# A change to a kernel

A Trainium2 kernel in Tile for eight cores. Each change is traced through the code before it is run; then its result is given, and at the end why.

## The inputs

From the reference program:

~~~python
D_MODEL = 1024
BATCH = 1
SEQ = 1024
DEPTH = 2
N_MIXERS = 2
N_A_LAYERS = (DEPTH + 1) // 2
N_B_LAYERS = DEPTH // 2
CHUNK = 128
GATE_WIDTH = D_MODEL
GATE_GROUPS = 8
GATE_GROUP_DIM = GATE_WIDTH // GATE_GROUPS
WINDOW_DILATIONS = ((128, 1), (512, 4), (2048, 16))
N_DIL_GROUPS = len(WINDOW_DILATIONS)
ATT_HEADS = 8
HEAD_DIM = 64
ATT_WIDTH = ATT_HEADS * HEAD_DIM
N_BUCKETS = 32
MAX_EXACT = N_BUCKETS // 2
REL_MAX_DISTANCE = max(w for w, _ in WINDOW_DILATIONS)
D_FF = 4 * D_MODEL
EPS = 1e-6
NEG_INF = -1e30
kernel_name = "interleaved_gmlp_dilated_attention_trunk"
_drawn_inputs = setup_float32
def setup_float32(seed: int = 0) -> dict:
    key = jax.random.key(0)
    ks = jax.random.split(key, 16)
    f32 = jnp.float32
    nrm = lambda k, shape, s: jax.random.normal(k, shape, f32) * s
    qkv_cols = 3 * N_DIL_GROUPS * ATT_HEADS * HEAD_DIM
    return {
        "x": jax.random.normal(ks[0], (BATCH, SEQ, D_MODEL), f32),
        "mix_norm_g": 1.0 + nrm(ks[1], (DEPTH, D_MODEL), 0.05),
        "mlp_norm_g": 1.0 + nrm(ks[2], (DEPTH, D_MODEL), 0.05),
        "final_norm_g": 1.0 + nrm(ks[3], (D_MODEL,), 0.05),
        "a_w_in": nrm(ks[4], (N_A_LAYERS, D_MODEL, 2 * GATE_WIDTH), D_MODEL ** -0.5),
        "a_ln_g": 1.0 + nrm(ks[5], (N_A_LAYERS, GATE_WIDTH), 0.05),
        "a_ln_b": nrm(ks[6], (N_A_LAYERS, GATE_WIDTH), 0.02),
        "a_w_s": nrm(ks[7], (N_A_LAYERS, GATE_GROUPS, CHUNK, CHUNK), CHUNK ** -0.5),
        "a_b_s": 1.0 + nrm(ks[8], (N_A_LAYERS, GATE_GROUPS, CHUNK), 0.1),
        "a_w_out": nrm(ks[9], (N_A_LAYERS, GATE_WIDTH, D_MODEL), GATE_WIDTH ** -0.5),
        "b_w_qkv": nrm(ks[10], (N_B_LAYERS, D_MODEL, qkv_cols), D_MODEL ** -0.5),
        "b_w_out": nrm(ks[11], (N_B_LAYERS, ATT_WIDTH, D_MODEL), ATT_WIDTH ** -0.5),
        "rel_bias": nrm(ks[12], (N_BUCKETS, N_DIL_GROUPS * ATT_HEADS), 0.5),
        "w_up": nrm(ks[13], (DEPTH, D_MODEL, D_FF), D_MODEL ** -0.5),
        "w_down": nrm(ks[14], (DEPTH, D_FF, D_MODEL), D_FF ** -0.5),
    }
def setup_float32(seed=0):
    import zlib
    import numpy as np
    out = dict(_drawn_inputs(seed))
    spreads = {}
    factors = {'a_ln_g': 2.7, 'a_ln_b': 6.621}
    for name, (base, spread) in spreads.items():
        noise = np.random.default_rng([zlib.crc32(name.encode()), seed]).standard_normal(out[name].shape)
        drawn = base * np.exp(spread * noise) if base else spread * noise
        out[name] = __import__('jax').numpy.asarray(drawn.astype(out[name].dtype))
    for name, factor in factors.items():
        out[name] = (out[name] * factor).astype(out[name].dtype)
    return out
def setup_inputs():
    return {k: jnp.asarray(v).astype(jnp.bfloat16) for k, v in setup_float32(0).items()}
~~~

## The kernel

This version passes the check below.

~~~python
import contextlib
import math
import ml_dtypes
import numpy as np
from concourse import bass, mybir
from concourse.libnrt import PhysicalAddress
from concourse.kernels.custom_comms.operand import DstId, remote_transfer
BF = mybir.dt.bfloat16
F32 = mybir.dt.float32
I32 = mybir.dt.int32
ACTF = mybir.ActivationFunctionType
ALU = mybir.AluOpType
AX = mybir.AxisListType
POOL = mybir.EngineType.Pool
GROUP = [list(range(8))]
D = 1024
EPS = 1e-6
NEG = -1e30
L0 = L1 = L2 = 383
def input_shard_spec():
    pair = ("core_a", "core_b")
    return {
        "x": (None, pair, None),
        "a_ln_g": (None, "hbm"),
        "a_ln_b": (None, "hbm"),
        "a_w_s": (None, "hbm", None, None),
        "a_b_s": (None, "hbm", None),
        "a_w_out": (None, "hbm", None),
        "w_up": (None, None, "hbm"),
        "w_down": (None, "hbm", None),
    }
def _bucket(dist):
    dist = np.asarray(dist)
    nf = np.maximum(dist, 1).astype(np.float32)
    large = 16 + (np.log(nf / 16) / math.log(2048 / 16) * 16).astype(np.int32)
    return np.where(dist < 16, dist, np.minimum(large, 31))
def _consts():
    c = np.zeros((128, 4, 128), np.float32)
    c[:, 0] = np.eye(128)
    for r in range(4):
        for k in range(32):
            t = 4 * k + r
            p = 32 * r + k
            c[127 - t, 1, p] = 1.0
            c[32 * r + 31 - k, 2, p] = 1.0
            c[p, 3, : t + 1] = 1.0
    n = L0 + L1 + L2
    hot = np.zeros((32, n), np.float32)
    neg = np.full((1, n), NEG, np.float32)
    def put(col, dist):
        hot[int(_bucket(np.array([dist]))[0]), col] = 1.0
        neg[0, col] = 0.0
    for i in range(L0):
        if 0 <= 255 - i <= 128:
            put(i, 255 - i)
    for i in range(L1):
        d = 255 - i
        if 0 <= d <= 128:
            put(L0 + i, 4 * d)
        if d >= 0 and d % 4 == 0:
            put(L0 + L1 + i, 4 * d)
    b = ml_dtypes.bfloat16
    return c.reshape(128, 512).astype(b), hot.astype(b), neg.astype(b)
def kernel(tc, ins, outs):
    nc = tc.nc
    PE, DVE, ACT, SP, GP = nc.tensor, nc.vector, nc.scalar, nc.sync, nc.gpsimd
    cpack, hot, neg = _consts()
    cpack_d = nc.inline_tensor(cpack, name="k_cpack")
    hot_d = nc.inline_tensor(hot, name="k_hot")
    neg_d = nc.inline_tensor(neg, name="k_neg")
    pid = nc.sync.partition_id()
    par = pid % 2
    def dep(later, earlier):
        tc.add_manual_dep(
            later.ins,
            earlier.ins.name,
            mybir.DependencyInfo(mybir.DependencyClass.Sync, mybir.DependencyReason.DATA),
            reason="queue order",
        )
    def after(later, earlier):
        tc.add_manual_dep(
            later.ins,
            earlier.ins.name,
            mybir.DependencyInfo(mybir.DependencyClass.NoSync, mybir.DependencyReason.DATA),
            reason="engine order",
        )
    class InOrder:
        def __init__(self, eng):
            self.eng, self.prev = eng, None
        def __getattr__(self, name):
            call = getattr(self.eng, name)
            def issue(*args, **kw):
                i = call(*args, **kw)
                if self.prev is not None:
                    after(i, self.prev)
                self.prev = i
                return i
            return issue
    with contextlib.ExitStack() as st:
        cp = st.enter_context(tc.sbuf_pool(name="cp", bufs=1))
        wp = st.enter_context(tc.sbuf_pool(name="wp", bufs=20))
        dp = st.enter_context(tc.tile_pool(name="dp", bufs=1, space=bass.MemoryType.DRAM))
        ps = st.enter_context(tc.psum_pool(name="ps", bufs=4))
        pst = contextlib.ExitStack()
        pb_ = [pst.enter_context(tc.psum_pool(name="pac0", bufs=4))]
        cur = [cp]
        def sb(shape, dt, name, tag=None, bufs=None):
            return cur[0].tile(shape, dt, name=name, tag=tag or name, bufs=bufs)
        def keep(shape, dt, name, tag=None, bufs=None):
            return cp.tile(shape, dt, name=name, tag=tag or name, bufs=bufs)
        def mm(shape=(128, 512), dt=F32):
            return ps.tile(list(shape), dt, name="mm", tag="mm", bufs=4)
        def acc():
            return pb_[0].tile([128, 1024], F32, name="acc", tag="acc", bufs=2)
        def acs():
            return [pb_[0].tile([128, 512], F32, name="ac", tag="ac", bufs=4) for _ in range(2)]
        def tr(shape):
            return mm(shape, BF)
        ones = keep([128, 128], BF, "ones")
        DVE.memset(ones[:], 1.0)
        epsc = keep([128, 1], F32, "epsc")
        DVE.memset(epsc[:], EPS)
        zt = keep([128, 512], BF, "zt")
        DVE.memset(zt[:], 0.0)
        def fill(n):
            for _ in range(n):
                PE.matmul(mm()[:], zt[:, 0:128], zt[:], start=True, stop=True)
        warm = keep([128, 1], F32, "warm")
        ACT.activation(warm[:], epsc[:], ACTF.Sqrt)
        fill(10)
        hO, rO, gO = ([keep([128, 512], F32, f"hO{f}") for f in range(2)], [keep([128, 1], F32, f"rO{f}") for f in range(2)], [keep([128, 512], BF, f"gO{f}") for f in range(2)])
        for f in range(2):
            for z in (hO[f], rO[f], gO[f]):
                GP.memset(z[:], 0.0)
        stA = contextlib.ExitStack()
        cur[0] = stA.enter_context(tc.sbuf_pool(name="pa", bufs=1))
        cpk = keep([128, 4, 128], BF, "cpk")
        ACT.dma_start(out=cpk[:], in_=cpack_d[:, :].rearrange("p (a f) -> p a f", a=4))
        ident, permA, permB, tril = (cpk[:, i, :] for i in range(4))
        gn = sb([32, 128], BF, "gn")
        ACT.dma_start(out=gn[0:16], in_=ins["mix_norm_g"].rearrange("l (kt p) -> (l kt) p", p=128))
        ACT.dma_start(out=gn[16:32], in_=ins["mlp_norm_g"].rearrange("l (kt p) -> (l kt) p", p=128))
        x16 = [sb([128, D], BF, f"x16_{s}") for s in range(2)]
        xv = ins["x"][0].rearrange("(c kk r) d -> c r kk d", c=2, r=4)
        for s in range(2):
            c = par if s == 0 else 1 - par
            SP.dma_start(out=x16[s][:], in_=xv[bass.ds(c, 1)])
        stream = []
        def piece(out, in_, depth=3):
            d = SP.dma_start(out=out, in_=in_)
            stream.append(d)
            if depth and len(stream) > depth:
                dep(d, stream[-1 - depth])
            return d
        def chunk(t, src, depth=3):
            n = t.shape[1] // 2
            a = piece(t[:, 0:n], src[:, 0:n], depth)
            piece(t[:, n : 2 * n], src[:, n : 2 * n], depth)
            return a
        wuv = ins["a_w_in"][0].rearrange("(kt p) f -> p kt f", p=128)
        wv = [wp.tile([128, 4, 512], BF, name="w", tag="w") for _ in range(2)]
        wu = [wp.tile([128, 4, 512], BF, name="w", tag="w") for _ in range(2)]
        for i in range(2):
            SP.dma_start(out=wv[i][:], in_=wuv[:, 4 * i : 4 * i + 4, bass.ds(par * 512 + 1024, 512)])
        for i in range(2):
            SP.dma_start(out=wu[i][:], in_=wuv[:, 4 * i : 4 * i + 4, bass.ds(par * 512, 512)])
        def bcast(t, row, n, eng):
            eng.dma_start(out=t[:], in_=bass.AP(row.tensor, row.offset, [[0, 128], [1, n]]))
        wsn = sb([128, 4, 128], BF, "wsn")
        wsv = ins["a_w_s"][0].rearrange("g (kk r) s -> r kk g s", r=4)
        for r in range(4):
            SP.dma_start(out=wsn[32 * r : 32 * r + 32], in_=wsv[r])
        bsr = sb([128, 4, 128], BF, "bsr")
        GP.memset(bsr[:], 0.0)
        SP.dma_start(out=bsr[0:1], in_=ins["a_b_s"][:, :, :])
        lng = sb([128, 512], BF, "lng")
        lnb = sb([128, 512], BF, "lnb")
        bcast(lng, ins["a_ln_g"][0], 512, SP)
        bcast(lnb, ins["a_ln_b"][0], 512, SP)
        wo_d = ins["a_w_out"][0].rearrange("(ct p) n -> p ct n", p=128)
        wo = [wp.tile([128, 2, 1024], BF, name="w", tag="w") for _ in range(2)]
        hold_wo = [chunk(wo[i], wo_d[:, 2 * i : 2 * i + 2, :]) for i in range(2)][1]
        def load_up(layer, depth=3):
            up_d = ins["w_up"][layer].rearrange("(kt p) f -> p kt f", p=128)
            up = [wp.tile([128, 8, 256], BF, name="w", tag="w") for _ in range(8)]
            parts = [chunk(up[c], up_d[:, :, 256 * c : 256 * c + 256], depth) for c in range(8)]
            return up, parts
        def load_dn(layer, depth=3):
            dn_d = ins["w_down"][layer].rearrange("(m p) n -> p m n", p=128)
            dn = [wp.tile([128, 2, 1024], BF, name="w", tag="w") for _ in range(8)]
            parts = [chunk(dn[c], dn_d[:, 2 * c : 2 * c + 2, :], depth) for c in range(8)]
            return dn, parts
        up0, parts = load_up(0)
        hold_up0 = parts[3]
        hots = keep([32, L0 + L1 + L2], BF, "hots")
        negs = keep([1, L0 + L1 + L2], BF, "negs")
        rel = keep([32, 3], BF, "rel")
        SP.dma_start(out=hots[:], in_=hot_d[:, :])
        SP.dma_start(out=negs[:], in_=neg_d[:, :])
        SP.dma_start(out=rel[:], in_=ins["rel_bias"].rearrange("b (g h) -> b g h", h=8)[:, :, bass.ds(pid, 1)].rearrange("b g h -> b (g h)"), allow_slow_non_contiguous=True)
        dn0, parts = load_dn(0)
        fdn0 = parts[0]
        uid = [0]
        junk = keep([128, D], BF, "junk")
        def small(n=1, name="sm"):
            uid[0] += 1
            return keep([128, n], F32, f"{name}{uid[0]}")
        def sumsq(src, p0, p1, out):
            n = src.shape[-1]
            ACT.activation(junk[p0:p1, 0:n], src, ACTF.Square, scale=1.0 / 32.0, accum_out=out)
        def rstd_act(ms, p0, p1):
            r = small()
            ACT.activation(r[p0:p1], ms, ACTF.Sqrt, bias=epsc[p0:p1])
            DVE.reciprocal(r[p0:p1], r[p0:p1])
            return r
        def rstd_dve(cols, dve=DVE):
            n = len(cols)
            a, x, t = small(n), small(n), small(n)
            for i, m in enumerate(cols):
                dve.tensor_scalar(a[:, i : i + 1], m, EPS, 256.0, ALU.add, ALU.mult)
            for i in range(n):
                dve.tensor_scalar(x[:, i : i + 1].bitcast(I32), a[:, i : i + 1].bitcast(I32), -0.5, 0x5F3759DF, ALU.mult, ALU.add)
            for c in (3.0, 12.0):
                for i in range(n):
                    X, T = x[:, i : i + 1], t[:, i : i + 1]
                    dve.scalar_tensor_tensor(T, X, a[:, i : i + 1], X, ALU.mult, ALU.mult)
                for i in range(n):
                    X, T = x[:, i : i + 1], t[:, i : i + 1]
                    dve.scalar_tensor_tensor(X, T, c, X, ALU.subtract, ALU.mult)
            return x
        def pair_move(cc, sem, moves):
            for arm in tc.SwitchCoreId([POOL], n=128):
                pd = PhysicalAddress.from_phys(int(arm) ^ 1)
                to = DstId(rid=arm.pa.rid, pnc=pd.pnc)
                w = 16 // len(moves)
                cc.remote_dma_fused(
                    [
                        remote_transfer(
                            dst_ids=[to],
                            dma_engine_mask=((1 << w) - 1) << (w * i),
                            remote_sem=sem.sem,
                            src=s,
                            dst=d,
                        )
                        for i, (s, d) in enumerate(moves)
                    ]
                )
        def pair_send(moves):
            dsts = [d for _, d in moves]
            with tc.collective(replica_groups=GROUP, shared_outs=dsts, sems=1, alternate_barrier_sems=True) as cc:
                pair_move(cc, cc.sems[0], moves)
                return cc.wait_inc(cc.sems[0], 16, acquire=dsts)
        def pair_send2(moves):
            dsts = [d for _, d in moves]
            with tc.collective(replica_groups=GROUP, shared_outs=dsts, sems=len(moves), alternate_barrier_sems=True) as cc:
                for i, m in enumerate(moves):
                    pair_move(cc, cc.sems[i], [m])
                return [cc.wait_inc(cc.sems[i], 16, acquire=[d]) for i, d in enumerate(dsts)]
        def chip_send(dst, src, **kw):
            with tc.collective(replica_groups=GROUP, shared_outs=[dst], sems=1, alternate_barrier_sems=True) as cc:
                inc = cc.remote_dma_broadcast_einops(dst, src, remote_sem=cc.sems[0], **kw)
                return cc.wait_inc(cc.sems[0], inc, acquire=[dst])
        gT = keep([128, 32], F32, "gT")
        t = tr([128, 32])
        PE.transpose(t[:], gn[:], ident[0:32, 0:32])
        DVE.tensor_copy(gT[:], t[:])
        def gcol(which, half=None):
            c0 = 8 * which + (4 * half if half is not None else 0)
            n = 4 if half is not None else 8
            return gT[:, c0 : c0 + n].unsqueeze(2).broadcast_to([128, n, 128])
        def to_feat(src, which, half, dst):
            t = tr([128, 4, 128])
            for k in range(4):
                kt = 4 * half + k
                PE.transpose(t[:, k, :], src[:, 128 * kt : 128 * kt + 128], ident)
            return DVE.tensor_tensor(dst, t[:], gcol(which, half), ALU.mult)
        yta = sb([128, 2, 8, 128], BF, "yta")
        stats = sb([128, 4, 6], F32, "stats")
        vg = [sb([128, 512], BF, f"vg{s}") for s in range(2)]
        ra = []
        for s in range(2):
            ss = small()
            sumsq(x16[s][:], 0, 128, ss[:])
            ra.append(rstd_act(ss[:], 0, 128))
        ys_ = [keep([128, D], BF, f"ya{s}", "y", 2) for s in range(2)]
        pv = [mm(), mm()]
        def vproj(s, kts):
            for kt in kts:
                PE.matmul(pv[s][:], yta[:, s, kt, :], wv[kt // 4][:, kt % 4, :], start=kt == 0, stop=kt == 7)
        y = ys_[0]
        DVE.tensor_scalar(y[:], x16[0][:], ra[0][:], None, ALU.mult)
        to_feat(y, 0, 0, yta[:, 0, 0:4])
        t = tr([128, 4, 128])
        for k in range(4):
            PE.transpose(t[:, k, :], y[:, 512 + 128 * k : 640 + 128 * k], ident)
        for k in range(4):
            ACT.mul(yta[:, 0, 4 + k], t[:, k, :], gT[:, 4 + k : 5 + k])
        y = ys_[1]
        DVE.tensor_scalar(y[:], x16[1][:], ra[1][:], None, ALU.mult)
        vproj(0, range(0, 4))
        to_feat(y, 0, 0, yta[:, 1, 0:4])
        vproj(0, range(4, 8))
        lastev = to_feat(y, 0, 1, yta[:, 1, 4:8])
        vproj(1, range(8))
        P, V, A = InOrder(PE), InOrder(DVE), InOrder(ACT)
        for s in range(2):
            A.activation(vg[s][:], pv[s][:], ACTF.Gelu)
            bst = V.bn_stats(stats[:, s, :], vg[s][:])
        pair_send([(stats[:, 0:2], stats[:, 2:4])])
        wsm = sb([128, 4, 128], BF, "wsm")
        for g in range(4):
            w_ = V.tensor_tensor(wsm[:, g, :].rearrange("p (r kk) -> p r kk", r=4), wsn[:, g, :].rearrange("p (kk r) -> p r kk", r=4), tril.rearrange("p (kk r) -> p r kk", r=4), ALU.mult)
        wst = sb([128, 4, 128], BF, "wst")
        ut = sb([128, 4, 2, 128], BF, "ut")
        pu = [mm([128, 2, 2, 128]) for _ in range(2)]
        def uproj(ct):
            first = None
            for kt in range(8):
                last = P.matmul(pu[ct // 2][:, ct % 2], wu[kt // 4][:, kt % 4, 128 * ct : 128 * ct + 128], yta[:, :, kt, :], start=kt == 0, stop=kt == 7)
                first = first or last
            return first, last
        def gate(c2):
            cs = slice(2 * c2, 2 * c2 + 2)
            return A.activation(ut[:, cs], pu[c2][:], ACTF.Gelu)
        uproj(0)
        uproj(1)
        gate(0)
        u2, l2 = uproj(2)
        t = tr([128, 4, 128])
        for g in range(4):
            x_ = P.transpose(t[:, g, :], wsm[:, g, :], ident)
        A.copy(wst[:], t[:])
        u3, l3 = uproj(3)
        gate(1)
        def hs(nh):
            return slice(512 * nh, 512 * nh + 512)
        pt = [sb([128, 4, 128], BF, f"pt{s}") for s in range(2)]
        h = keep([128, D], F32, "h")
        h16 = keep([128, D], BF, "h16")
        aown = acs()
        mix = [mm([128, 4, 128]) for _ in range(2)]
        mv = small(4, "mv").rearrange("p (s c) -> p s c", s=2)
        bag = V.bn_aggr(mv[:, 1, :], stats[:, 1:3, :])
        dep(hold_wo, bst)
        V.bn_aggr(mv[:, 0, :], stats[:, 0:4:3, :])
        r = rstd_dve([mv[:, 0, 1:2], mv[:, 1, 1:2]], V)
        nmr = small(2)
        V.scalar_tensor_tensor(nmr[:], mv[:, :, 0], -1.0, r[:], ALU.mult, ALU.mult)
        vc = [sb([128, 512], BF, f"vc{s}") for s in range(2)]
        V.tensor_scalar(vc[1][:], vg[1][:], r[:, 1:2], nmr[:, 1:2], ALU.mult, ALU.add)
        A.activation(vc[0][:], vg[0][:], ACTF.Identity, bias=nmr[:, 0:1], scale=r[:, 0:1])
        for s in (1, 0):
            V.tensor_tensor(vc[s][:], vc[s][:], lng[:], ALU.mult)
        prev, last = l3, None
        for s in (1, 0):
            p = mix[s]
            x_ = P.matmul(p[:], ones[:], bsr[:].rearrange("p g (kk r) -> p g r kk", r=4), start=True, stop=False)
            for g in range(4):
                P.matmul(p[:, g, :], lnb[:, 128 * g : 128 * g + 128], wst[:, g, :], start=False, stop=False)
            for g in range(4):
                prev = P.matmul(p[:, g, :], vc[s][:, 128 * g : 128 * g + 128], wst[:, g, :], start=False, stop=g == 3)
            V.tensor_tensor(pt[s][:], p[:], ut[:, :, s, :], ALU.mult)
        for nh in range(2):
            x_ = P.matmul(aown[nh][:], ident, x16[0][:, hs(nh)], start=True, stop=False)
        recv = [sb([128, 512], BF, f"recvA{nh}") for nh in range(2)]
        sndA = [sb([128, 512], BF, f"sndA{nh}") for nh in range(2)]
        aoth = acs()
        for nh in range(2):
            for ct in range(4):
                P.matmul(aoth[nh][:], pt[1][:, ct, :], wo[ct // 2][:, ct % 2, hs(nh)], start=ct == 0, stop=ct == 3)
            cpA = A.copy(sndA[nh][:], aoth[nh][:])
        gotA = pair_send2([(sndA[nh][:], recv[nh][:]) for nh in range(2)])
        dep(hold_up0, cpA)
        for nh in range(2):
            for ct in range(4):
                P.matmul(aown[nh][:], pt[0][:, ct, :], wo[ct // 2][:, ct % 2, hs(nh)], start=False, stop=ct == 3)
        def enter_mlp(a, base, layer):
            hT = [keep([128, 8, 128], BF, f"hT{o}_{layer}", f"hT{o}", 1) for o in range(2)]
            for nh in range(2):
                DVE.tensor_tensor(h16[:, hs(nh)], a[nh][:], base[nh], ALU.add)
                t = tr([128, 4, 128])
                for k in range(4):
                    kt = 4 * nh + k
                    PE.transpose(t[:, k, :], h16[:, 128 * kt : 128 * kt + 128], ident)
                if nh == 0:
                    for k in range(4):
                        ACT.mul(hT[0][:, k], t[:, k, :], gT[:, 16 + k : 17 + k])
                else:
                    last = DVE.tensor_tensor(hT[0][:, 4:8], t[:], gcol(2, 1), ALU.mult)
            got = pair_send([(hT[0][:], hT[1][:])])
            if layer == 0:
                dep(fdn0, got)
            ss = small(2)
            for nh in range(2):
                after(DVE.tensor_tensor(h[:, hs(nh)], a[nh][:], base[nh], ALU.add), last)
                sumsq(h[:, hs(nh)], 0, 128, ss[:, nh : nh + 1])
            r2 = small()
            DVE.scalar_tensor_tensor(r2[:], ss[:, 0:1], EPS, ss[:, 1:2], ALU.add, ALU.add)
            DVE.reciprocal(r2[:], r2[:])
            if layer == 0:
                ACT.activation(warm[:], r2[:], ACTF.Exp, scale=0.0)
            return hT, r2
        def relu2(dst, p):
            rl = keep([128, 512], BF, "rl", "rl", 2)
            ACT.activation(rl[:], p, ACTF.Relu)
            DVE.tensor_tensor(dst, rl[:].rearrange("p (a b) -> p a b", b=dst.shape[-1]), rl[:].rearrange("p (a b) -> p a b", b=dst.shape[-1]), ALU.mult)
        hT, r2 = enter_mlp(aown, [q[:] for q in recv], 0)
        stA.close()
        cur[0] = st.enter_context(tc.sbuf_pool(name="pb", bufs=1))
        wq = sb([128, 8, 9, 64], BF, "wq")
        wq_d = ins["b_w_qkv"][0].rearrange("(kt p) (c h e) -> p kt c h e", p=128, c=9, h=8)
        for i, c in enumerate((0, 1, 3, 4, 2, 5, 6, 7, 8)):
            piece(wq[:, :, i, :], wq_d[:, :, c, bass.ds(pid, 1), :].rearrange("p k h e -> p k (h e)"))
        gfin = keep([128, D], BF, "gfin")
        def bias_tables():
            LT = L0 + L1 + L2
            vec = sb([1, LT], BF, "vec")
            for i in range(3):
                o = L0 * i
                p = mm([1, 512])
                PE.matmul(p[:, 0:L0], rel[:, i : i + 1], hots[:, o : o + L0], start=True, stop=True)
                DVE.tensor_tensor(vec[:, o : o + L0], p[:, 0:L0], negs[:, o : o + L0], ALU.add)
            vecd = dp.tile([1, LT], BF, name="vecd")
            ACT.dma_start(out=vecd[:], in_=vec[:])
            bt0 = sb([128, 256], BF, "bt0")
            vd = vecd[:]
            ACT.dma_start(out=bt0[:], in_=bass.AP(vd.tensor, vd.offset, [[1, 128], [1, 256]]))
            bt12 = sb([128, 2, 352], BF, "bt12")
            for r4 in range(4):
                ACT.dma_start(out=bt12[32 * r4 : 32 * r4 + 32], in_=bass.AP(vd.tensor, vd.offset + L0, [[1, 32], [L1, 2], [1, 352]]))
            return bt0, bt12
        def up_bank(p, up, ms, src, first):
            steps = [(mi, kt) for mi in range(len(ms)) for kt in range(8)]
            if first:
                steps = [(mi, kt) for kt in range(4) for mi in range(len(ms))] + [(mi, kt) for mi in range(len(ms)) for kt in range(4, 8)]
            prev = None
            for i, (mi, kt) in enumerate(steps):
                m = ms[mi]
                x_ = PE.matmul(
                    p[:, mi, :],
                    up[m // 2][:, kt, 128 * (m % 2) : 128 * (m % 2) + 128],
                    src[:, kt, :],
                    start=i == 0 if first else kt == 0,
                    stop=i == len(steps) - 1 if first else kt == 7,
                )
                if first and prev is not None:
                    after(x_, prev)
                prev = x_
        h1 = [keep([128, 16, 128], BF, f"h1_{o}_0", f"h1_{o}", 1) for o in range(2)]
        for o in range(2):
            if o == 1:
                bt0, bt12 = bias_tables()
            for m4 in range(4):
                p = mm([128, 4, 128])
                up_bank(p, up0, range(4 * m4, 4 * m4 + 4), hT[o], o == 0 and m4 == 0)
                relu2(h1[o][:, 4 * m4 : 4 * m4 + 4, :], p[:].rearrange("p a b -> p (a b)"))
        def down(a, src, dn, nh, ms=range(16), cs=None):
            for m in ms:
                last = PE.matmul(a[:, 0 : (cs.stop - cs.start) if cs else 512], src[:, m, :], dn[m // 2][:, m % 2, cs or hs(nh)], start=m == 0, stop=m == 15)
            return last
        ev = sb([128, 4, 8, 2, 128], BF, "ev", "ev", 1)
        snd = [keep([128, 512], BF, f"snd0{nh}", f"snd{nh}", 2) for nh in range(2)]
        rcv = [keep([128, 512], BF, f"rcv0{nh}", f"rcv{nh}", 2) for nh in range(2)]
        ysd = [sb([128, 2, 128], BF, f"ysd{q}") for q in range(4)]
        sp2 = small(4)
        ao = [mm(), mm()]
        for nh in range(2):
            down(ao[nh], h1[1], dn0, nh)
            ACT.copy(snd[nh][:], ao[nh][:])
        pair_send2([(snd[nh][:], rcv[nh][:]) for nh in range(2)])
        for nh in range(2):
            DVE.scalar_tensor_tensor(h[:, hs(nh)], rcv[nh][:], r2[:], h[:, hs(nh)], ALU.mult, ALU.add)
        aw = [pb_[0].tile([128, 512], F32, name="ac", tag="ac", bufs=4) for _ in range(4)]
        settle = []
        def leave0(q, pe=PE):
            cs = slice(256 * q, 256 * q + 256)
            DVE.scalar_tensor_tensor(h16[:, cs], aw[q][:, 0:256], r2[:], h[:, cs], ALU.mult, ALU.add)
            t = tr([128, 2, 128])
            for k in range(2):
                kt = 2 * q + k
                pe.transpose(t[:, k, :], h16[:, 128 * kt : 128 * kt + 128], ident)
            last = DVE.tensor_tensor(ysd[q][:], t[:], gT[:, 8 + 2 * q : 10 + 2 * q].unsqueeze(2).broadcast_to([128, 2, 128]), ALU.mult)
            incs.append(cc.remote_dma_broadcast_einops(evs[q], ysd[q][:].rearrange("p k t -> p (k t)"), remote_sem=cc.sems[q], repeat="R p f -> S p R f"))
            if q:
                cc.wait_inc(cc.sems[q - 1], incs[q - 1], acquire=[evs[q - 1]])
            after(DVE.scalar_tensor_tensor(h[:, cs], aw[q][:, 0:256], r2[:], h[:, cs], ALU.mult, ALU.add), last)
            sumsq(h[:, cs], 0, 128, sp2[:, q : q + 1])
        rrow = sb([2, 128], BF, "rrow")
        rall = sb([2, 8, 128], BF, "rall")
        evs = [ev[:, q].rearrange("p r k t -> p r (k t)") for q in range(4)]
        incs = []
        agx = contextlib.ExitStack()
        cc = agx.enter_context(tc.collective(replica_groups=GROUP, shared_outs=evs + [rall[:]], sems=5, alternate_barrier_sems=True))
        for q in range(4):
            cs = slice(256 * q, 256 * q + 256)
            down(aw[q], h1[0], dn0, None, range(0, 8), cs)
            if q:
                leave0(q - 1)
            last_dn = down(aw[q], h1[0], dn0, None, range(8, 16), cs)
        P = InOrder(PE)
        qk2 = [mm(), mm()]
        def toks(kt, b0, b1):
            return ev[:, kt // 2, b0:b1, kt % 2, :]
        def proj1(out, w0, nh, kt):
            P.matmul(out, wq[:, kt, w0 : w0 + 2, :], toks(kt, 4 * nh, 4 * nh + 4), start=kt == 0, stop=kt == 7)
        P.prev = last_dn
        for kt in range(2):
            proj1(qk2[0][:], 4, 0, kt)
        leave0(3, P)
        ss = small()
        DVE.tensor_reduce(ss[:], sp2[:], AX.X, ALU.add)
        r = rstd_dve([ss[:]])
        V, A = InOrder(DVE), InOrder(ACT)
        pst.close()
        pb_[0] = pst.enter_context(tc.psum_pool(name="pac1", bufs=2, reuse_waits="tile"))
        qka = [acc(), acc()]
        qa = [t_[:, 0:512] for t_ in qka]
        ka = [t_[:, 512:1024] for t_ in qka]
        def proj3(nh, q, outs=(0, 1, 2)):
            for i in outs:
                out, w0 = ((qa[nh], 0), (ka[nh], 2), (qk2[nh][:], 4))[i]
                for kt in (2 * q, 2 * q + 1):
                    proj1(out, w0, nh, kt)
        proj3(0, 0, (0, 1))
        proj3(1, 0, (2, 0, 1))
        rl2 = sb([128, 2], BF, "rl2")
        DVE.tensor_copy(rl2[:, 0:1], r[:])
        DVE.tensor_tensor(rl2[:, 1:2], r[:], rl2[:, 0:1], ALU.subtract)
        p = mm([2, 128])
        proj3(0, 1, (0,))
        P.matmul(p[:], rl2[:], ident, start=True, stop=True)
        ACT.copy(rrow[:], p[:])
        incs.append(cc.remote_dma_broadcast_einops(rall[:], rrow[:], remote_sem=cc.sems[4], repeat="R p f -> S p R f"))
        cc.wait_inc(cc.sems[3], incs[3], acquire=[evs[3]])
        cc.wait_inc(cc.sems[4], incs[4], acquire=[rall[:]])
        agx.close()
        Rb = [sb([128, 4, 128], F32, f"Rb{nh}") for nh in range(2)]
        rtok = sb([128, 8], F32, "rtok")
        q01, k01 = (sb([128, 8, 128], BF, n) for n in ("q01", "k01"))
        q2, k2 = (sb([64, 8, 128], BF, n) for n in ("q2", "k2"))
        v0 = [sb([128, 4, 64], BF, f"v0{nh}") for nh in range(2)]
        v12 = [sb([128, 4, 2, 64], BF, f"v12{nh}") for nh in range(2)]
        osb = sb([128, 8, 64], BF, "osb")
        def scale_rows(nh):
            p = mm([128, 4, 128])
            P.matmul(p[:], ones[0:2], rall[:, 4 * nh : 4 * nh + 4, :], start=True, stop=True)
            return A.copy(Rb[nh][:], p[:])
        def f4(ap):
            return ap.rearrange("p (b t) -> p b t", b=4)
        def put_q2(nh):
            bs = slice(4 * nh, 4 * nh + 4)
            raw = sb([64, 512], F32, "raw", "raw", 1)
            A.mul(raw[:], qk2[nh][0:64], 0.125)
            GP.tensor_tensor(q2[:, bs, :], f4(raw[:]), Rb[nh][0:64], ALU.mult)
        def put_qk(nh):
            bs = slice(4 * nh, 4 * nh + 4)
            V.tensor_tensor(k01[:, bs, :], f4(ka[nh]), Rb[nh][:], ALU.mult)
            V.scalar_tensor_tensor(q01[:, bs, :], f4(qa[nh]), 0.125, Rb[nh][:], ALU.mult, ALU.mult)
            V.tensor_tensor(k2[:, bs, :], f4(qk2[nh][64:128]), Rb[nh][64:128], ALU.mult)
        def val_feat(nh, p=None, kts=range(8)):
            if p is None:
                p = mm([128, 4, 128])
            for kt in kts:
                P.matmul(p[:], wq[:, kt, 7:9, :], toks(kt, 4 * nh, 4 * nh + 4), start=kt == 0, stop=kt == 7)
            return p
        def val_feat_out(nh, p):
            vt = sb([128, 4, 4, 32], BF, "vt", "vt", 2)
            V.tensor_tensor(vt[:].rearrange("p r c k -> p c r k"), p[:].rearrange("p c (r k) -> p c r k", r=4), Rb[nh][:].rearrange("p c (r k) -> p c r k", r=4), ALU.mult)
            return vt
        def val_tok(nh):
            p = mm([128, 4, 64])
            for b in range(4):
                for kt in range(8):
                    P.matmul(p[:, b, :], toks(kt, 4 * nh + b, 4 * nh + b + 1).rearrange("p b t -> p (b t)"), wq[:, kt, 6, :], start=kt == 0, stop=kt == 7)
            return p
        def val_tok_out(nh, p):
            V.tensor_tensor(v0[nh][:], p[:], rtok[:, 4 * nh : 4 * nh + 4].unsqueeze(2).broadcast_to([128, 4, 64]), ALU.mult)
        def val_turn(nh, vt):
            t = tr([128, 4, 128])
            for r4 in range(4):
                P.transpose(t[:, r4, :], vt[:, r4].rearrange("p c k -> p (c k)"), ident)
            A.copy(v12[nh][:].rearrange("p r g d -> p r (g d)"), t[:])
        pr, rden, ptA, ptB, spx = {}, {}, {}, {}, {}
        def dims(b):
            w0 = 256 if b else 128
            nb = 4 if b < 4 else 8
            return w0, nb, 32 * nb, 512 - 32 * nb, 512 + w0 + 32 * nb
        def S(b):
            w0, nb, nk, s0, s1 = dims(b)
            spx[b] = sp = acc()
            j0 = 256 - 32 * (b + 1)
            g1, g0, g2 = sp[:, s0:512], sp[:, 512 : 512 + w0], sp[:, 512 + w0 : s1]
            b0 = bt0[:, 256 - w0 : 256].rearrange("p (b kk r) -> p b r kk", kk=32, r=4)
            P.matmul(g1, permB, bt12[:, 0, j0 : j0 + nk], start=True, stop=False)
            P.matmul(g0, permA, b0, start=True, stop=False)
            P.matmul(g2, permB, bt12[:, 1, j0 : j0 + nk], start=False, stop=False)
            kb = b - 1 if b else 0
            rs = [slice(32 * r4, 32 * r4 + 32) for r4 in range(4)]
            for r in rs:
                P.matmul(g1[r], q01[64:128, b, r], k01[64:128, 0:nb, r], start=False, stop=True)
            for r in rs:
                P.matmul(g0[r], q01[0:64, b, r], k01[0:64, kb : b + 1, :], start=False, stop=False)
            for r in rs:
                P.matmul(g2[r], q2[:, b, r], k2[:, 0:nb, r], start=False, stop=True)
        nms = {}
        def top(b):
            w0, nb, nk, s0, s1 = dims(b)
            nms[b] = sb([128, 1], F32, "nm", "nm", 3)
            V.tensor_reduce(nms[b][:], spx[b][:, s0:s1], AX.X, ALU.max, negate=True)
        def ex(b):
            w0, nb, nk, s0, s1 = dims(b)
            pr[b] = sb([128, 768], BF, "pr", "pr", 3)
            den = sb([128, 1], F32, "den", "den", 3)
            A.activation(pr[b][:, 0 : s1 - s0], spx[b][:, s0:s1], ACTF.Exp, bias=nms[b][:], accum_out=den[:])
            rden[b] = sb([128, 1], F32, "rden", "rden", 3)
            return den
        def T(b, den):
            w0, nb, nk, s0, s1 = dims(b)
            nt = (s1 - s0) // 128
            nv = nt // 2
            ptA[b] = sb([128, 3, 128], BF, "ptA", "ptA", 2)
            ptB[b] = sb([128, 3, 128], BF, "ptB", "ptB", 2)
            tA, tB = tr([128, nv, 128]), tr([128, nt - nv, 128])
            for i in range(nt):
                P.transpose(tA[:, i, :] if i < nv else tB[:, i - nv, :], pr[b][:, 128 * i : 128 * i + 128], ident)
            V.tensor_copy(ptA[b][:, 0:nv], tA[:])
            def second():
                A.copy(ptB[b][:, 0 : nt - nv], tB[:])
            V.reciprocal(rden[b][:], den[:])
            return second
        def PV(b):
            w0, nb, nk, s0, s1 = dims(b)
            nt = (s1 - s0) // 128
            nv = nt // 2
            lhs = [ptA[b][:, i, :] for i in range(nv)] + [ptB[b][:, i, :] for i in range(nt - nv)]
            op = mm([128, 64])
            n0, nm_ = w0 // 128, nb // 4
            v0t = [v0[j // 4][:, j % 4, :] for j in range(b + 1 - n0, b + 1)]
            gm = [(nm_ + i, [v] * 4) for i, v in enumerate(v0t)]
            gm += [(m, [v12[m][:, r4, 0, :] for r4 in range(4)]) for m in range(nm_)]
            gm += [(nm_ + n0 + m, [v12[m][:, r4, 1, :] for r4 in range(4)]) for m in range(nm_)]
            gm.sort(key=lambda e: e[0])
            for j, (i, vs) in enumerate(gm):
                for r4 in range(4):
                    rs = slice(32 * r4, 32 * r4 + 32)
                    P.matmul(op[rs], lhs[i][:, rs], vs[r4], start=j == 0, stop=j == len(gm) - 1)
            V.tensor_scalar(osb[:, b, :], op[:], rden[b][:], None, ALU.mult)
        hlo = keep([128, D], BF, "hlo", "hlo", 1)
        GP.tensor_tensor(hlo[:], h[:], h16[:], ALU.subtract)
        proj3(0, 1, (1, 2))
        proj3(0, 2)
        rcp = scale_rows(0)
        p = mm([128, 8])
        for b in range(8):
            P.matmul(p[:, b : b + 1], rall[:, b, :], ones[0:2, 0:1], start=True, stop=True)
        A.copy(rtok[:], p[:])
        proj3(0, 3)
        scale_rows(1)
        put_q2(0)
        put_qk(0)
        vf = val_feat(0)
        S(1)
        top(1)
        e1 = ex(1)
        vtok = val_tok(0)
        vt = val_feat_out(0, vf)
        val_tok_out(0, vtok)
        proj3(1, 1)
        val_turn(0, vt)
        T(1, e1)()
        S(2)
        top(2)
        e2 = ex(2)
        proj3(1, 2)
        PV(1)
        T(2, e2)()
        S(3)
        top(3)
        e3 = ex(3)
        proj3(1, 3)
        put_qk(1)
        PV(2)
        T(3, e3)()
        put_q2(1)
        vtok = val_tok(1)
        PV(3)
        val_tok_out(1, vtok)
        vf = val_feat(1, None, range(0, 4))
        den = {}
        S(4)
        top(4)
        den[4] = ex(4)
        val_feat(1, vf, range(4, 8))
        vt = val_feat_out(1, vf)
        S(5)
        top(5)
        val_turn(1, vt)
        seq = [4, 5, 6, 7, 0]
        for i, b in enumerate(seq):
            nxt, nx2 = seq[i + 1 : i + 2], seq[i + 2 : i + 3]
            for j in nx2:
                S(j)
                top(j)
            if i:
                PV(seq[i - 1])
            for j in nxt:
                den[j] = ex(j)
            T(b, den[b])()
        PV(0)
        row = ins["final_norm_g"][:]
        fgf = SP.dma_start(out=gfin[:], in_=bass.AP(row.tensor, row.offset, [[0, 128], [1, D]]))
        bo = [wp.tile([128, 2, 1024], BF, name="w", tag="w") for _ in range(2)]
        bo_d = ins["b_w_out"][0].rearrange("(ct p) n -> p ct n", p=128)
        fbo = None
        for i in range(2):
            f = chunk(bo[i], bo_d[:, 2 * i : 2 * i + 2, :], 6)
            fbo = fbo or f
        dep(fbo, rcp)
        dep(fgf, rcp)
        up1, _ = load_up(1, 6)
        dn1, pdn1 = load_dn(1, 6)
        A.activation(warm[:], den[0][:], ACTF.Sqrt)
        pst.close()
        pb_[0] = st.enter_context(tc.psum_pool(name="pac2", bufs=4, reuse_waits="tile"))
        a = acs()
        for nh in range(2):
            P.matmul(a[nh][:], ident, h16[:, hs(nh)], start=True, stop=False)
            P.matmul(a[nh][:], ident, hlo[:, hs(nh)], start=False, stop=False)
        oall = sb([128, 8, 64], BF, "oall")
        a2a = chip_send(oall[:], osb[:], rearrange="R p S f -> S p R f")
        ot = [sb([128, 2, 128], BF, f"ot{i}") for i in range(2)]
        for i in range(2):
            t = tr([128, 2, 128])
            for c in range(2):
                ct = 2 * i + c
                P.transpose(t[:, c, :], oall[:, 2 * ct : 2 * ct + 2, :].rearrange("p a b -> p (a b)"), ident)
            (V.tensor_copy if i == 0 else A.copy)(ot[i][:], t[:])
        for nh in range(2):
            for ct in range(4):
                P.matmul(a[nh][:], ot[ct // 2][:, ct % 2, :], bo[ct // 2][:, ct % 2, hs(nh)], start=False, stop=ct == 3)
        hT = [keep([128, 8, 128], BF, f"hT{o}_1", f"hT{o}", 1) for o in range(2)]
        hb = keep([128, D], BF, "hb", "hlo", 1)
        dep(pdn1[6], A.copy(hb[:, 0:512], a[0][:]))
        A.copy(hb[:, 512:1024], a[1][:])
        for nh in range(2):
            t = tr([128, 4, 128])
            for k in range(4):
                kt = 4 * nh + k
                P.transpose(t[:, k, :], hb[:, 128 * kt : 128 * kt + 128], ident)
            for k0 in ((0, 2) if nh == 0 else (0,)):
                k1 = k0 + 2 if nh == 0 else 4
                c0 = 24 + 4 * nh
                V.tensor_tensor(hT[0][:, 4 * nh + k0 : 4 * nh + k1], t[:, k0:k1], gT[:, c0 + k0 : c0 + k1].unsqueeze(2).broadcast_to([128, k1 - k0, 128]), ALU.mult)
        pair_send([(hT[0][:], hT[1][:])])
        ss = small(2)
        for nh in range(2):
            V.tensor_copy(h[:, hs(nh)], a[nh][:])
            ACT.activation(junk[:, 0:512], a[nh][:], ACTF.Square, scale=1.0 / 32.0, accum_out=ss[:, nh : nh + 1])
        r2 = small()
        DVE.scalar_tensor_tensor(r2[:], ss[:, 0:1], EPS, ss[:, 1:2], ALU.add, ALU.add)
        DVE.reciprocal(r2[:], r2[:])
        h1 = [keep([128, 16, 128], BF, f"h1_{e}_1", f"h1_{e}", 1) for e in range(2)]
        fin = sb([128, 2, 8, 512], BF, "fin", "ev", 1)
        ov = outs[0][0].rearrange("(R kk r) (c d) -> r c kk R d", kk=32, r=4, c=2)
        h1x = h1[1][:].rearrange("p m (f w t) -> p m f w t", f=2, w=2)
        for f in range(2):
            t0 = 64 + 32 * f
            for j in range(2):
                q = slice(64 * j + 32, 64 * j + 64)
                DVE.tensor_copy(hO[f][q], h[t0 : t0 + 32, hs(j)])
                DVE.tensor_copy(rO[f][q], r2[t0 : t0 + 32])
        gL = sb([128, 512], BF, "gL")
        pairs = sb([128, 128], F32, "pairs")
        for j in range(2):
            GP.tensor_copy(gL[64 * j : 64 * j + 64], gfin[64 * j : 64 * j + 64, hs(j)])
            GP.tensor_tensor(pairs[:, 64 * j : 64 * j + 64], ident[:, 0:64], ident[:, 64:128], ALU.add)
        def up_half(e):
            cs = slice(64 * e, 64 * e + 64)
            for o in (0, 1):
                for m8 in range(2):
                    p = mm([128, 8, 64])
                    up_bank(p, up1, range(8 * m8, 8 * m8 + 8), hT[o][:, :, cs], e == 0 and o == 0 and m8 == 0)
                    ms = slice(8 * m8, 8 * m8 + 8)
                    if e == 0:
                        relu2(h1[0][:, ms, 64 * o : 64 * o + 64], p[:].rearrange("p a b -> p (a b)"))
                    else:
                        rl = keep([128, 512], BF, "rl", "rl", 2)
                        ACT.activation(rl[:], p[:].rearrange("p a b -> p (a b)"), ACTF.Relu)
                        for f in range(2):
                            v = rl[:].rearrange("p (m f t) -> p m f t", m=8, f=2)[:, :, f]
                            DVE.tensor_tensor(h1x[:, ms, f, 1 - o], v, v, ALU.mult)
        def gather(srcs, dsts, stream):
            n = len(srcs)
            with tc.collective(replica_groups=GROUP, shared_outs=dsts, sems=n, alternate_barrier_sems=True, stream=stream) as cc:
                incs = [cc.remote_dma_broadcast_einops(dsts[i], srcs[i], remote_sem=cc.sems[i], repeat="R p f -> S p R f") for i in range(n)]
                for i in range(n):
                    cc.wait_inc(cc.sems[i], incs[i], acquire=[dsts[i]])
        up_half(0)
        Q, W = InOrder(PE), InOrder(DVE)
        a = acs() + [mm()]
        hy = keep([128, D], F32, "hy")
        sq = small(3)
        cuts = [slice(0, 512), slice(512, 896), slice(896, 1024)]
        snds = [keep([128, 512], BF, f"snd1{i}", f"snd{i}", 2 if i < 2 else 1) for i in range(3)]
        rcvs = [keep([128, 512], BF, f"rcv1{i}", f"rcv{i}", 2 if i < 2 else 1) for i in range(3)]
        got = [rcvs[i][0:64, 0 : cs.stop - cs.start] for i, cs in enumerate(cuts)]
        with tc.collective(replica_groups=GROUP, shared_outs=got, sems=3, alternate_barrier_sems=True, stream="pair") as cc:
            for i, cs in enumerate(cuts):
                n = cs.stop - cs.start
                for m in range(16):
                    Q.matmul(a[i][:, 0:n], h1[0][:, m, :], dn1[m // 2][:, m % 2, cs], start=m == 0, stop=m == 15)
                ACT.copy(snds[i][64:128, 0:n], a[i][64:128, 0:n])
                pair_move(cc, cc.sems[i], [(snds[i][64:128, 0:n], got[i])])
                if i:
                    cc.wait_inc(cc.sems[i - 1], 16, acquire=[got[i - 1]])
            cc.wait_inc(cc.sems[2], 16, acquire=[got[2]])
        for i, cs in enumerate(cuts):
            n = cs.stop - cs.start
            H = h[0:64, cs]
            W.scalar_tensor_tensor(H, a[i][0:64, 0:n], r2[0:64], H, ALU.mult, ALU.add)
            W.scalar_tensor_tensor(H, got[i], r2[0:64], H, ALU.mult, ALU.add)
            sumsq(H, 0, 64, sq[0:64, i : i + 1])
            W.tensor_tensor(hy[0:64, cs], H, gfin[0:64, cs], ALU.mult)
        ss = small()
        W.scalar_tensor_tensor(ss[0:64], sq[0:64, 0:1], sq[0:64, 1:2], sq[0:64, 2:3], ALU.add, ALU.add)
        r = rstd_act(ss[0:64], 0, 64)
        y = [keep([128, 512], BF, f"ye{c}", "y", 2) for c in range(2)]
        DVE.tensor_scalar(y[0][0:64], hy[0:64, 0:512], r[0:64], None, ALU.mult)
        ACT.mul(y[1][0:64], hy[0:64, 512:1024], r[0:64])
        parts = [(slice(32 * i, 32 * i + 32), c) for c in range(2) for i in range(2)]
        up_half(1)
        gather([y[c][q] for q, c in parts], [fin[q, c] for q, c in parts], "early")
        for q, c in parts:
            SP.dma_start(out=ov[q.start // 32, c], in_=fin[q, c])
        cuts = [slice(0, 384), slice(384, 512)]
        accs = [acs() for _ in range(2)]
        def down_late(f, i, ms):
            cs = cuts[i]
            for m in ms:
                for j in range(2):
                    Q.matmul(accs[f][i][64 * j : 64 * j + 64, 0 : cs.stop - cs.start], h1[1][:, m, 64 * f : 64 * f + 64], dn1[m // 2][:, m % 2, 512 * j + cs.start : 512 * j + cs.stop], start=m == 0, stop=m == 15)
        def swap_late(f, m0, more=()):
            snds = [keep([128, 512], BF, f"sndL{f}{i}", f"snd{i}", 2) for i in range(2)]
            got = [[gO[f][64 * j + 32 : 64 * j + 64, cs] for j in range(2)] for cs in cuts]
            with tc.collective(replica_groups=GROUP, shared_outs=got[0] + got[1] + [d for _, d in more], sems=2 + len(more), alternate_barrier_sems=True, stream="pair") as cc:
                for i, cs in enumerate(cuts):
                    n = cs.stop - cs.start
                    down_late(f, i, range(0 if i else m0, 16))
                    ACT.copy(snds[i][:, 0:n], accs[f][i][:, 0:n])
                    pair_move(cc, cc.sems[i], [(snds[i][64 * j : 64 * j + 32, 0:n], got[i][j]) for j in range(2)])
                    if i:
                        cc.wait_inc(cc.sems[0], 16, acquire=got[0])
                cc.wait_inc(cc.sems[1], 16, acquire=got[1])
                incs = [cc.remote_dma_broadcast_einops(d, y_, remote_sem=cc.sems[2 + i], repeat="R p f -> S p R f") for i, (y_, d) in enumerate(more)]
                for i, (y_, d) in enumerate(more):
                    cc.wait_inc(cc.sems[2 + i], incs[i], acquire=[d])
        sql = [small(2) for _ in range(2)]
        hyL = {}
        def own_late(f):
            for i, cs in enumerate(cuts):
                W.scalar_tensor_tensor(hO[f][:, cs], accs[f][i][:, 0 : cs.stop - cs.start], rO[f][:], hO[f][:, cs], ALU.mult, ALU.add)
        def add_late(f, i):
            H, cs = hO[f][:, cuts[i]], cuts[i]
            W.scalar_tensor_tensor(H, gO[f][:, cs], rO[f][:], H, ALU.mult, ALU.add)
            sumsq(H, 0, 128, sql[f][:, i : i + 1])
        def scaled(f):
            hyL[f] = keep([128, 512], F32, f"hyL{f}", "hyL", 2)
            W.tensor_tensor(hyL[f][:], hO[f][:], gL[:], ALU.mult)
        def norm_late(f):
            p = mm([128, 1])
            for i in range(2):
                Q.matmul(p[:], pairs[:], sql[f][:, i : i + 1], start=i == 0, stop=i == 1)
            r = small()
            ACT.activation(r[:], p[:], ACTF.Sqrt, bias=epsc[:])
            W.reciprocal(r[:], r[:])
            return r
        def out_late(f, r):
            yL, last = rows_late(f, r)
            send_late(f, yL)
            return last
        def rows_late(f, r):
            yL = [keep([128, 512], BF, f"yL{f}{j}", *((("hlo", 1), ("yl", 1))[j] if f else ("y", 2))) for j in range(2)]
            W.tensor_scalar(yL[0][32:64], hyL[f][32:64], r[32:64], None, ALU.mult)
            if f:
                last = ACT.mul(yL[1][96:128], hyL[f][96:128], r[96:128])
            else:
                last = W.tensor_scalar(yL[1][96:128], hyL[f][96:128], r[96:128], None, ALU.mult)
            return yL, last
        def ends_late(f, yL):
            return [(yL[j][64 * j + 32 : 64 * j + 64], fin[64 + 32 * j : 96 + 32 * j, f]) for j in range(2)]
        def send_late(f, yL):
            srcs, dsts = zip(*ends_late(f, yL))
            gather(list(srcs), list(dsts), f"late{f}")
        swap_late(0, 0)
        own_late(0)
        add_late(0, 0)
        add_late(0, 1)
        scaled(0)
        down_late(1, 0, range(12))
        yL0, fy = rows_late(0, norm_late(0))
        swap_late(1, 12, ends_late(0, yL0))
        own_late(1)
        add_late(1, 0)
        add_late(1, 1)
        scaled(1)
        last = out_late(1, norm_late(1))
        for f in range(2):
            for j in range(2):
                d = (SP if f == 0 or j == 0 else ACT).dma_start(out=ov[2 + f, j], in_=fin[64 + 32 * j : 96 + 32 * j, f])
                if f == 0 and j == 1:
                    dep(d, last)
~~~

## The check

Each version is built for the chip and then run in the instruction-level simulator with its race detector on. The run must end, and the outputs must be finite and agree with the reference within bounds. A version can fail by a data race, a semaphore race, a deadlock, NaN or inf, wrong values, a read of memory that it has not written, or a refusal by the build. The simulator fills memory that was never written with NaN and refuses most reads of bytes that still belong to an earlier tile. Tile gives a tile its slot at its first write; tiles of one tag take their slots in the order in which the code first writes them, while other ready work may be reordered; a deadlock over slots is found when the kernel is built. The race detector takes semaphore waits and drains, with what follows from them, as order. Queue order serves between TensorE's matmuls and transposes, except in the row-tile case below; on another engine it does not order a compute instruction's write after an earlier compute instruction's read, whatever the distance. It also counts as data races, when nothing orders them, two engines on one PSUM bank and 32-partition quadrant, reads included; two matmuls from different row tiles of one tiling mode into one bank and quadrant; and two Pool instructions in which different Q7 cores both read or both write the same 16 partitions, the cores being counted from each operand's start partition. A wait on an engine's compute instruction covers its earlier compute instructions. Most reads of SBUF or PSUM bytes last written under another tensor's name are refused, padding included.

## Change 1, to the kernel above

~~~diff
--- before.py
+++ after.py
@@ -896,9 +896,16 @@
         add_late(0, 0)
         add_late(0, 1)
         scaled(0)
-        down_late(1, 0, range(12))
-        yL0, fy = rows_late(0, norm_late(0))
-        swap_late(1, 12, ends_late(0, yL0))
+        both = small(2)
+        W.tensor_copy(both[32:64], sql[0][96:128])
+        W.tensor_copy(both[96:128], sql[0][32:64])
+        W.tensor_tensor(both[:], both[:], sql[0][:], ALU.add)
+        r = small()
+        W.tensor_tensor(r[:], both[:, 0:1], both[:, 1:2], ALU.add)
+        ACT.activation(r[:], r[:], ACTF.Sqrt, bias=epsc[:])
+        W.reciprocal(r[:], r[:])
+        yL0, fy = rows_late(0, r)
+        swap_late(1, 0, ends_late(0, yL0))
         own_late(1)
         add_late(1, 0)
         add_late(1, 1)
~~~

### Trace

1. The diff has one hunk, after `scaled(0)`.
 - `down_late(1, 0, range(12))` goes; it ran twelve of sixteen accumulation steps into `accs[1][0]`.
 - `norm_late(0)` goes for f = 0: one `mm` PSUM tile, two matmuls with `pairs`, one Sqrt, one reciprocal.
 - `both = small(2)` is new: [128, 2] F32 in `cp` under a fresh tag. Two DVE copies write `both[32:64]` and `both[96:128]`, and a full-height add follows in place.
 - `r = small()` is new: [128, 1] F32, written by an add, a Sqrt on ACT and a reciprocal.
 - `rows_late(0, r)` takes the new `r`; `swap_late(1, 0, ...)` now starts its first cut at m = 0.

2. Does the accumulation of `accs[1][0]` stay whole? The old form ran m = 0..11 outside and `range(0 if i else m0, 16)` with m0 = 12 inside. Now m0 = 0. For i = 0 the loop runs m = 0 (`start=m == 0` true), a middle trip m = 8 with neither flag, and m = 15 with `stop=m == 15`. For each m, j = 0 writes partitions 0:64 and j = 1 writes 64:128, columns 0:384. For i = 1 the range is 0..15 as before. The group is complete, with the same sixteen products in the same order.

3. Do the PSUM slots change? `accs` makes two `acs()`, four `ac` tiles with bufs=4, and the first write of `accs[1][0]` still comes after those of `accs[0][0]` and `accs[0][1]`. One `mm` tile fewer is asked for, so the ring of four loses one user. `Q` carries the late matmuls in code order, and no TensorE instruction now stands between the two swaps. The new chain waits on `sql[0]`, whose writers in `add_late(0, 0)` and `add_late(0, 1)` read what comes from `swap_late(0, 0)`; nothing in that waits on `swap_late(1, ...)`. No cycle arises here.

4. Are the collective's waits still matched? `swap_late(1, 0, ends_late(0, yL0))` keeps `sems=2 + len(more)` = 4. The pair moves raise sems 0 and 1 by 16 each, waited at 16; the two broadcasts use sems 2 and 3 with their own returned increments. Apart from the `swap_late` call, whose increments and waits the added line issues again, no removed line carried an increment or a wait. Semaphores are unaffected.

5. Is the arithmetic the same on the rows that matter? `pairs` is built from `ident[:, 0:64]` + `ident[:, 64:128]`, repeated for both halves. Output row 40 of the old matmul is therefore sql[40] + sql[104], summed over both columns. New: `both[32:64]` takes `sql[0][96:128]`, so row 40 holds sql[104]; adding `sql[0][:]` gives sql[40] + sql[104] in each column. The add of columns 0 and 1 then gives the same total. Row 104 mirrors it. Sqrt with `epsc` and the reciprocal match `norm_late`. On rows 32:64 and 96:128 the value is right.

6. Are the new operands legal? The copies have one SBUF input each; input and output start in different quadrants (96 to 32, 32 to 96). The hang condition in the Trainium skill's VectorE page needs an instruction with two SBUF tensor inputs starting in different quadrants, and a copy has only one. The add takes `both[:]` and `sql[0][:]`, both starting at partition 0. `W.tensor_tensor(r[:], both[:, 0:1], both[:, 1:2], ALU.add)` also starts both at 0. All are F32 in SBUF, so no PSUM or output-width rule applies.

7. Are they ordered? `sql[0]` is written by `sumsq(H, 0, 128, sql[f][:, i : i + 1])` on ACT, and the DVE copies read it; the dependency is tracked by tile access, so a semaphore is generated. The same holds for copy to add on DVE, add to Sqrt, and Sqrt to reciprocal. `W` adds engine order only and does not replace those waits. No unordered pair shows.

8. Who writes each byte of `both` before its first full read? `both` comes from `small(2)`, that is `keep([128, n], F32, f"{name}{uid[0]}")`: a fresh name and tag, with no memset. The writes are:
 - `W.tensor_copy(both[32:64], sql[0][96:128])`, partitions 32..63;
 - `W.tensor_copy(both[96:128], sql[0][32:64])`, partitions 96..127.
 Partitions 0..31 and 64..95 have no writer. The next line is `W.tensor_tensor(both[:], both[:], sql[0][:], ALU.add)`. It reads `both[:]`, all 128 partitions, as in0. So 64 partitions × 8 bytes are read unwritten.

9. Could some earlier initialisation cover those rows? At the top, `for z in (hO[f], rO[f], gO[f]): GP.memset(z[:], 0.0)` zeroes the three late tiles, which keeps rows 0:32 and 64:96 of `hO` at zero and so makes `sql[0]` finite on all 128 rows. `both` is not in that list. The in-place output covers those rows only after the input has been read. The old route needed no such seed: the matmul with `pairs` read the fully written `sql` and wrote all 128 rows of `p`. Nothing closes the question.

10. How far does it travel? Rows 0..31 and 64..95 of `both` are NaN in the simulator. `r[:]` is added, rooted and inverted at full height, so it holds NaN on those rows. `rows_late` reads only `r[32:64]` and `r[96:128]`, so the final output rows stay finite. The fault is therefore not met at the output; it is met at the add, where memory that this version never wrote is read. NaN in `both` and `r` follows from that read.

11. Space: one extra tiny tile in `cp` net of the one dropped; growth is small.

12. Weighing: accumulation, slots, semaphores, operand rules and live-row arithmetic hold. The in-place add over `both[:]` reads partitions 0..31 and 64..95, which no line writes, on every schedule. The forecast is a failure by a read of unwritten memory at that add. NaN on the way is the same fault one step later and ranks second.

Verdict before the run: it reads memory that it has not written, or goes out of bounds (chance of passing: 4 in 100).

### Result

The version read memory that it had not written, or went out of bounds.

~~~text
concourse.bass_interp.WorkerFailure: Worker process crashed during simulation: 1 (exit code 1), 2 (exit code 1), 3 (exit code 1), 4 (exit code 1), 5 (exit code 1), 6 (exit code 1), 7 (exit code 1), 8 (exit code 1)
Worker 1 raised RuntimeError: Attempt to read data for sbuf tensor sm24_4052 (id: 236) accessed memory that's partially uninitialized
(The other workers' errors are in this exception's `raised`, and on stderr.)
~~~

## Trying a fix

Step 8 found this fault. Counting calls of `small` makes `sm24` the tile `both`, its 24th, so the message names the input of the full-height add. The repair tried here gives partitions 0..31 and 64..95 finite values; one zero fill before the copies also keeps `r` fully written.

~~~diff
--- before.py
+++ after.py
@@ -898,4 +898,5 @@
         scaled(0)
         both = small(2)
+        W.memset(both[:], 0.0)
         W.tensor_copy(both[32:64], sql[0][96:128])
         W.tensor_copy(both[96:128], sql[0][32:64])
~~~

The fill writes all 128 rows before the two copies replace the live ones, so the add, `Sqrt` and reciprocal read only written, finite data. Idle rows of `sql[0]` are zero, so `r` stays finite there. The fill overlaps the copies on the same engine, which Tile tracks. It needs no new tile, PSUM slot or semaphore. What remains is a fault of the changed late sequence hidden behind the early stop, which the trace did not show. Chance of passing: 90 in 100.

The patched version passed the check.

The run confirms that the zero fill closes the read; no fault hidden behind the early stop showed, though the patched version was not run on a chip. The patch cures the fault for the check and keeps the change whole. It gives up nothing but one more Vector instruction in the `W` chain. Limiting the add, the column sum, the Sqrt and the reciprocal to 32..63 and 96..127 would be another place to mend; no run tested that.

## Why change 1 failed

The rule that decides the case is the check's: most reads of bytes that this version has not written are refused, this add's among them. Before the change, the matmul with `pairs` read fully written `sql` and wrote every row of its result.

A chip's outputs would not be harmed. The Trainium skill's VectorE page makes each partition an independent lane, and `rows_late` reads only `r[32:64]` and `r[96:128]`, so stale rows reach no output. A chip was not run.

On a chip. Only the checker objects to this; by the code and the pages no harm to the result on a chip follows (not run).

The trace in hindsight. The forecast was right, and step 8 decided it. Step 9 has one loose count: it says the memset "zeroes the three late tiles", but the loop over `f` in `range(2)` zeroes six, three for each `f`; its conclusion about `hO` holds. Step 10's NaN on the way was not met, since the run stopped at the read; in the patched version every row of `both` is finite. The passing run also bears out, for the simulator, steps 2 to 7 on accumulation, slots, waits, arithmetic, operands and ordering, whose lines the patched version keeps.

To carry over. When a matmul that fills every row is replaced by partition-sliced copies into a fresh tile, list the partitions the copies write against those the next full-height instruction reads, even if the later consumer uses only the written rows.
